# A change to a kernel

A Trainium2 kernel in raw Bass. Each change is traced through the code before it is run; then its result is given, and at the end why.

## The inputs

From the reference program:

~~~python
D_MODEL = 1024
BATCH = 1
SEQ = 256
DEPTH = 1
RMS_EPS = 1e-6
NEG_BIG = -1e30
TINY = 1e-20
HG_HEADS = 4
HG_DK = 128
HG_DV = 128
HG_CHUNK = 64
MOBA_HEADS = 4
MOBA_DH = 128
MOBA_BLOCK = 256
MOBA_TOPK = 3
MOBA_Q_CHUNK = 32
DSA_HEADS = 4
DSA_DH = 128
DSA_KV_RANK = 256
IDX_HEADS = 8
IDX_DIM = 64
DSA_TOPK_MAX = 256
DSA_Q_BLOCK = 128
REL_BUCKETS = 32
REL_MAX_DIST = 2048
N_BRANCH = 3
D_FF = ((8 * D_MODEL // 3 + 255) // 256) * 256
HG_W = HG_HEADS * HG_DV
MOBA_W = MOBA_HEADS * MOBA_DH
DSA_W = DSA_HEADS * DSA_DH
IN_SIZES = (HG_HEADS * HG_DK, HG_HEADS * HG_DK, HG_W, HG_W,
            MOBA_W, MOBA_W, MOBA_W,
            DSA_W, DSA_KV_RANK,
            IDX_HEADS * IDX_DIM, IDX_DIM, IDX_HEADS,
            N_BRANCH * D_MODEL)
IN_WIDTH = sum(IN_SIZES)
kernel_name = 'hybrid_hgrn2_moba_dsa_gated_block'
_drawn_inputs = setup_inputs
def setup_inputs(seed: int = 0) -> dict:
    key = jax.random.key(seed)
    ks = jax.random.split(key, 24)
    f32 = jnp.float32
    def nrm(k, shape, scale):
        return jax.random.normal(k, shape, f32) * scale
    def gain(k, shape):
        return 1.0 + 0.05 * jax.random.normal(k, shape, f32)
    return {
        'x': nrm(ks[0], (BATCH, SEQ, D_MODEL), 1.0),
        'w_in': nrm(ks[1], (DEPTH, D_MODEL, IN_WIDTH), D_MODEL ** -0.5),
        'pre_mix_norm': gain(ks[2], (DEPTH, D_MODEL)),
        'post_mix_norm': gain(ks[3], (DEPTH, D_MODEL)),
        'pre_ffn_norm': gain(ks[4], (DEPTH, D_MODEL)),
        'post_ffn_norm': gain(ks[5], (DEPTH, D_MODEL)),
        'hg_lb_logits': nrm(ks[6], (DEPTH, HG_HEADS * HG_DK), 0.5),
        'hg_norm_w': gain(ks[7], (DEPTH, HG_DV)),
        'dsa_kv_norm': gain(ks[8], (DEPTH, DSA_KV_RANK)),
        'dsa_w_uk': nrm(ks[9], (DEPTH, DSA_KV_RANK, DSA_HEADS, DSA_DH), DSA_KV_RANK ** -0.5),
        'dsa_w_uv': nrm(ks[10], (DEPTH, DSA_KV_RANK, DSA_HEADS, DSA_DH), DSA_KV_RANK ** -0.5),
        'idx_k_norm_w': gain(ks[11], (DEPTH, IDX_DIM)),
        'idx_k_norm_b': nrm(ks[12], (DEPTH, IDX_DIM), 0.02),
        'rel_bias': nrm(ks[13], (REL_BUCKETS, MOBA_HEADS + DSA_HEADS), 0.5),
        'w_branch_a': nrm(ks[14], (DEPTH, HG_W, D_MODEL), HG_W ** -0.5),
        'w_branch_b': nrm(ks[15], (DEPTH, MOBA_W, D_MODEL), MOBA_W ** -0.5),
        'w_branch_c': nrm(ks[16], (DEPTH, DSA_W, D_MODEL), DSA_W ** -0.5),
        'w_out': nrm(ks[17], (DEPTH, D_MODEL, D_MODEL), D_MODEL ** -0.5),
        'w_ffn_in': nrm(ks[18], (DEPTH, D_MODEL, 2 * D_FF), D_MODEL ** -0.5),
        'w_ffn_out': nrm(ks[19], (DEPTH, D_FF, D_MODEL), D_FF ** -0.5),
    }
def setup_inputs(seed=0):
    import zlib
    import numpy as np
    out = dict(_drawn_inputs(seed))
    spreads = {}
    factors = {'dsa_kv_norm': 2.813, 'hg_norm_w': 3.543}
    for name, (base, spread) in spreads.items():
        noise = np.random.default_rng([zlib.crc32(name.encode()), seed]).standard_normal(out[name].shape)
        drawn = base * np.exp(spread * noise) if base else spread * noise
        out[name] = __import__('jax').numpy.asarray(drawn.astype(out[name].dtype))
    for name, factor in factors.items():
        out[name] = (out[name] * factor).astype(out[name].dtype)
    return out
~~~

## The kernel

This version passes the check below. Parts that the changes do not touch are left out, as marked.

~~~python
from contextlib import ExitStack
import concourse.bass as bass
import numpy as np
from concourse import mybir
F32 = mybir.dt.float32
F32R = mybir.dt.float32r
U8 = mybir.dt.uint8
ALU = mybir.AluOpType
ACT = mybir.ActivationFunctionType
AX = mybir.AxisListType
P = 128
D = 1024
S = 256
TT = S // P
KT = D // P
H = 4
HW = H * P
# ... lines 18 to 27 left out
BUCKETS, TW, SKEW = 32, 384, 16
# ... lines 29 to 46 left out
BLOCKS = plan_blocks()
BLOCK = {n: b for b, (n, _, _) in enumerate(BLOCKS)}
def plan_units():
    units = []
    for b, (name, n, w) in enumerate(BLOCKS):
        if name == "out0":
            units += [(b + c, kt + k, w) for kt in (0, n // 2) for c in range(2) for k in range(0, n // 2, 2)]
        elif name != "out1":
            units += [(b, kt, w) for kt in range(0, n, 2)]
        if name == "dq":
            units += [(BLOCK["uk"], 0, HW), (BLOCK["uv"], 0, HW)]
    return units[:-2]
UNITS = plan_units()
OFFSETS = [int(v) for v in np.cumsum([0] + [P * 2 * w for _, _, w in UNITS])]
LAST_UNIT = {BLOCKS[b][0]: u for u, (b, _, _) in enumerate(UNITS)}
# ... lines 62 to 67 stand in the diff
NSTRIP = P // STRIP
IN_STRIP = [w for w in LEVELS if 2 * w <= STRIP]
HALF_STRIP = STRIP // 2
N_MASKS = len(IN_STRIP) * HALF_STRIP
JOBS = (["hT00", "hT10", "hT01", "hT11", "rel", "ckvT", "iqT0", "iqT1", "kc0", "kc1", "vc0", "vc1", "ikT"]
        + [f"ix{i}" for i in range(6)] + ["dqT0", "dqT1", "hfT0", "hfT1", "hqT0", "hqT1",
                                          "diag", "L1", "dl0", "dl1", "dl2", "L2", "L4", "L8", "mqT0", "mqT1", "L16",
# ... lines 75 to 81 left out
def bias_runs():
    n = np.arange(S)
    half = BUCKETS // 2
    nf = np.maximum(n, half).astype(np.float32)
    large = half + (np.log(nf / half) / np.log(2048 / half) * (BUCKETS - half)).astype(np.int32)
    return np.where(n < half, n, np.minimum(large, BUCKETS - 1))
def constants():
# ... lines 89 to 92 left out
    hot = np.zeros((BUCKETS + 1, TW), np.float32)
    bucket = bias_runs()
    for m in range(TW):
        dist = S - 1 - m
        hot[bucket[dist] if dist >= 0 else BUCKETS, m] = 1.0
    return eye, np.ascontiguousarray(strips), hot
COLS = {"pre_mix": (0, 8), "lb": (8, 12), "kv_norm": (12, 14), "ik_w": (14, 15), "ik_b": (15, 16)}
NCOLS = 16
def build_block(nc, w_stream, x_in, cols_in, eye_in, levels_in, hot_in, rel_in,
                hg_norm, post_mix, pre_ffn, post_ffn, out):
    ctx = ExitStack()
    with ctx:
        def sb(name, shape, dt=F32, stack=ctx):
            return stack.enter_context(nc.sbuf_tensor(name, shape, dt))
        def sem(name):
            return ctx.enter_context(nc.semaphore(name))
        ring = ExitStack()
        raw = sb("raw", [P, RING, 1024], stack=ring)
        ring.close()
        wl = sb("wl", [P, RING, 1024], F32R)
        wh = sb("wh", [P, SPLIT, 1024], F32R)
        hTh = sb("hTh", [P, KT, S], F32R)
        hTl = sb("hTl", [P, KT, S], F32R)
        eye = sb("eye", [P, P])
        cols = sb("cols", [P, NCOLS])
# ... lines 118 to 121 left out
        yh = [sb(f"yh{b}", [P, H, S], F32R) for b in range(3)]
        yl = [sb(f"yl{b}", [P, H, S], F32R) for b in range(3)]
# ... lines 124 to 129 left out
        ckvT = sb("ckvT", [P, RT, S], stack=early)
        ikT = sb("ikT", [P, S], stack=early)
        ckvh, ckvl = yh[0][:, 0:RT], yl[0][:, 0:RT]
        hqT = sb("hqT", [P, H, S], stack=early)
        iqT = hqT
        kT = sb("kT", [P, H, S], stack=early)
        pre = sb("pre", [P, H, S], stack=early)
        qp = sb("qp", [P, H, S], stack=early)
        near = sb("near", [P, H * TT, STRIP], stack=early)
        tri = sb("tri", [P, H, TW], stack=early)
        qT = sb("qT", [P, H, S], stack=early)
        kcT = sb("kcT", [P, H, S], stack=early)
# ... lines 142 to 145 left out
        bias = sb("bias", [P, 2 * H, S], stack=early)
        prob = sb("prob", [P, H * TW], stack=early)
        probT = sb("probT", [P, H * TW], stack=early)
        rel = sb("rel", [BUCKETS + 1, 2 * H], stack=early)
# ... lines 150 to 153 left out
        hot = work[0:BUCKETS + 1]
# ... lines 155 to 166 left out
        mTh = sb("mTh", [P, KT, S], F32R, stack=merging)
        mTl = sb("mTl", [P, KT, S], F32R, stack=merging)
        merged = sb("merged", [P, TT, D], stack=merging)
        h2 = sb("h2", [P, TT, D], stack=merging)
        mow = sb("mow", [P, TT, D], stack=merging)
        merging.close()
        fT_h = sb("fTh", [P, FT, S], F32R, stack=late)
        fT_l = sb("fTl", [P, FT, S], F32R, stack=late)
        late.close()
        bank = [ctx.enter_context(nc.psum_tensor(f"bank{b}", [P, 512], F32)) for b in range(8)]
# ... lines 177 to 183 stand in the diff
        bank_read = [sem(f"bank_read{b}") for b in range(8)]
        x_loaded = [[sem(f"x_loaded{t}{c}") for c in range(2)] for t in range(TT)]
        eye_loaded, cols_loaded = sem("eye_loaded"), sem("cols_loaded")
        rel_loaded, post_loaded, hgn_loaded = sem("rel_loaded"), sem("post_loaded"), sem("hgn_loaded")
        x1_loaded, lvl_loaded = sem("x1_loaded"), sem("lvl_loaded")
        lb_ready, gates_scaled, sums_inverted = sem("lb_ready"), sem("gates_scaled"), sem("sums_inverted")
        tri_zeroed, tri_near = sem("tri_zeroed"), sem("tri_near")
        rel_row, rel_stored, bias_loaded = sem("rel_row"), sem("rel_stored"), sem("bias_loaded")
        act_step, dve_step, pool_step = sem("act_step"), sem("dve_step"), sem("pool_step")
        names = """
            ckv_high ckv_low ckv_ready down_mean down_rstd down_squares exp_done fT_high final_ready
            gates_ready h2_high h2_input h2_rstd hT_high hT_ready hg_sig ik_ready ik_rstd ik_squares
            lat_rstd lat_squares lb_delta level_built logits_max mT_high merged o_rstd o_squares
# ... lines 197 to 199 left out
        s = {n: sem(n) for n in names}
        def block_bank(name, t):
            n = BLOCK[name]
            return 2 * (n % 2) + t, n // 2
# ... lines 204 to 206 left out
        def wait_block(eng, name, t):
            b, n = block_bank(name, t)
            eng.wait_ge(bank_full[b], n + 1)
            return bank[b]
        def wait_job(eng, name):
            b, n = job_bank(name)
            eng.wait_ge(bank_full[b], n + 1)
            return bank[b]
        def block_read(name, t):
            b, n = block_bank(name, t)
            return bank_read[b], n + 1
        def job_read(name):
            b, n = job_bank(name)
            return bank_read[b], n + 1
        def after_job(eng, name):
            eng.wait_ge(*job_read(name))
        def after_block(eng, name):
            eng.wait_ge(*block_read(name, TT - 1))
        def wait_unit_used(eng, u):
            b, kt, _ = UNITS[u]
            name, n_kt, _ = BLOCKS[b]
            if kt + 2 == n_kt:
# ... lines 229 to 232 left out
            else:
                eng.wait_ge(unit_used, NOT_LAST[u])
        X_SS, X_RS, LAT_SS, LAT_RS, IK_MEAN, IK_SS, IK_RS = 0, 2, 4, 6, 8, 10, 12
        LB, OML, ONE = 16, 20, 24
# ... lines 237 to 241 left out
        def col(name, i=0):
            a = COLS[name][0] + i
            return cols[:, a:a + 1]
        def stat(i, n=1):
            return st[:, i:i + n]
        tri3 = tri[:]
        prob3 = prob[:].rearrange("p (h k) -> p h k", h=H)
        probT3 = probT[:].rearrange("p (h k) -> p h k", h=H)
        lvl3 = lvl[:].rearrange("p (l k) -> p l k", l=len(IN_STRIP))
        tri4 = tri[:].rearrange("p h (a k) -> p h a k", k=P)
        def half_kt(ap, t, j):
            return ap[:, 4 * j:4 * j + 4, t * P:(t + 1) * P]
        def heads(ap, n=H):
# ... lines 255 to 260 stand in the diff
            x_rows = x_in.rearrange("o (t p) d -> p (o t) d", p=P)
# ... lines 262 to 278 stand in the diff
                    sp.dma_start(scratch.rearrange("(h p m) -> h p m", h=2 * H, p=SKEW), rows).then_inc(rel_stored, 16)
                if BIAS_LOAD <= u < BIAS_LOAD + P // SKEW:
                    if u == BIAS_LOAD:
                        sp.wait_ge(rel_stored, 16)
                    q = (u - BIAS_LOAD) * SKEW
                    skewed = bass.AP(scratch.tensor, P - 1 - q, [[TW - 1, SKEW], [SKEW * TW, 2 * H], [1, S]])
                    sp.dma_start(bias[q:q + SKEW], skewed).then_inc(bias_loaded, 16)
                if u == FIRST_UNIT["branch11"] - 1:
                    sp.wait_ge(s["merged"], 4)
                    sp.dma_start(x1[:], x_rows).then_inc(x1_loaded, 16)
                    sp.dma_start(wf, pre_ffn.to_broadcast([P, D])).then_inc(x1_loaded, 16)
                if u == LAST_UNIT["down0"]:
                    sp.wait_ge(s["x1_ready"], TT)
                    sp.dma_start(post[:], post_ffn.to_broadcast([P, D])).then_inc(post_loaded, 16)
            y_rows = out.rearrange("o (t p) d -> p (o t) d", p=P)
            for t in range(TT):
                for c in range(2):
                    sl = slice(c * 512, (c + 1) * 512)
                    sp.wait_ge(s["final_ready"], 2 * t + c + 1)
                    sp.dma_start(y_rows[:, t, sl], mo[:, t, sl]).then_inc(s["stored"], 16)
            sp.wait_ge(s["stored"], 16 * 2 * TT)
        @block.scalar
        def _(act):
            last = [None]
            n_steps = [0]
            next_unit = [0]
            def did(ins, semaphore=None, value=None):
                if semaphore is None:
                    n_steps[0] += 1
                    semaphore, value = act_step, n_steps[0]
                ins.then_inc(semaphore, 1)
                last[0] = (semaphore, value)
            def settle():
                act.wait_ge(*last[0])
            def high_until(u_end):
# ... lines 314 to 347 stand in the diff
                    act.wait_ge(x_loaded[t][c], 16)
                    if t or c:
                        settle()
                    did(act.activation(relu[:, c], x0[:, t, c * 512:(c + 1) * 512], ACT.Square,
                                       accum_out=stat(OUT_P + 2 * t + c)), s["x_squares"], 2 * t + c + 1)
            act.wait_ge(s["lb_delta"], 1)
            did(act.activation(stat(ONE, H), stat(ONE, H), ACT.Exp), s["one_exp"], 1)
            high_until(7)
            def stage_copy(name, slot, w, src_units):
                high_until(src_units)
                act.wait_ge(s["x_rstd"], 1)
                for t in range(TT):
                    ps = wait_block(act, name, t)
                    did(act.activation(stage[:, slot, t, 0:w], ps[:, 0:w], ACT.Copy, scale=stat(X_RS + t)), *block_read(name, t))
# ... lines 362 to 366 left out
            def copy_jobs(jobs, dst):
                for i, name in enumerate(jobs):
                    ps = wait_job(act, name)
                    did(act.activation(dst(i), ps[:, 0:512], ACT.Copy), *job_read(name))
            def flat(ap, i):
                return ap[:, 2 * i:2 * i + 2, :].rearrange("p h t -> p (h t)")
            high_until(12)
            after_job(act, "ckvT")
            did(act.activation(ckvh, ckvT[:], ACT.Copy), s["ckv_high"], 1)
            high_until(13)
            copy_jobs(["iqT0"], lambda i: flat(iqT, 0))
            high_until(15)
# ... lines 379 to 381 left out
            high_until(18)
            copy_jobs(["vc0", "vc1"], lambda i: vc[:, i, :])
            for i in range(6):
                high_until(19 + i // 2)
# ... lines 386 to 388 left out
                did(act.activation(relu[:, i % 2], ps[:, 0:512], ACT.Relu, scale=DI ** -0.5), *job_read(f"ix{i}"))
            stage_copy("hf", 0, 512, 21)
            high_until(22)
            copy_jobs(["dqT0", "dqT1"], lambda i: flat(qT, i))
            high_until(24)
            for i in range(2):
                ps = wait_job(act, f"hfT{i}")
                did(act.activation(flat(pre, i), ps[:, 0:512], ACT.Sigmoid))
                did(act.activation(flat(kT, i), ps[:, 0:512], ACT.Sigmoid, scale=-1.0), *job_read(f"hfT{i}"))
            act.wait_ge(lb_ready, 1)
            settle()
            for h in range(H):
                did(act.activation(kT[:, h], kT[:, h], ACT.Copy, scale=stat(OML + h)))
                did(act.activation(pre[:, h], pre[:, h], ACT.Identity, bias=stat(LB + h), scale=stat(OML + h)), gates_scaled, h + 1)
            wait_job(act, "ikT")
            stage_copy("hq", 1, 512, 25)
            high_until(27)
# ... lines 406 to 417 left out
            def probT_copy(jobs):
                for i, name in enumerate(jobs):
                    ps = wait_job(act, name)
                    did(act.activation(probT[:, 512 * i:512 * (i + 1)], ps[:, 0:512], ACT.Copy), *job_read(name))
            def y_high(jobs, b, k):
                for i, name in enumerate(jobs):
                    ps = wait_job(act, name)
                    did(act.activation(flat(yh[b], i), ps[:, 0:512], ACT.Copy), s["y_high"], 2 * k + i + 1)
            def tokens(name, dst, units):
                high_until(units)
                for t in range(TT):
                    ps = wait_block(act, name, t)
                    did(act.activation(dst[:, t, :], ps[:, 0:512], ACT.Copy, scale=stat(X_RS + t)), *block_read(name, t))
            def normalise(k):
                act.wait_ge(sums_inverted, k + 1)
                for t in range(TT):
                    for h in range(H):
                        row = prob3[:, h, 0:P] if t == 0 else prob3[:, h, P:TW]
                        ins = act.activation(row, row, ACT.Copy, scale=stat(RCP + 8 * k + t * H + h))
# ... lines 437 to 440 left out
            def spread_near():
                act.wait_ge(tri_zeroed, 1)
                after_job(act, "L16")
                for n in range(NSTRIP):
                    sl = slice(n * STRIP, (n + 1) * STRIP)
                    did(act.activation(tri4[sl, :, 0:3:2, sl], near[sl].rearrange("p (h t) k -> p h t k", t=TT), ACT.Copy), tri_near, n + 1)
# ... lines 447 to 473 left out
            def gates(i, c):
                b = BRANCHES[i]
                name = f"gate{b}{c}"
                high_until(LAST_UNIT[name] + 4)
                if c:
                    after_block(act, f"branch{b}0")
                for t in range(TT):
                    ps = wait_block(act, name, t)
                    did(act.activation(sig[:, b, t], ps[:, 0:512], ACT.Sigmoid, scale=stat(X_RS + t)), *block_read(name, t))
            gates(0, 0)
            high_until(51)
# ... lines 485 to 487 left out
            high_until(54)
            y_high(["yaT0", "yaT1"], 0, 2)
            gates(2, 0)
            high_until(FIRST_UNIT[f"gate{BRANCHES[0]}1"] + 5)
            for j in range(2):
                ps = wait_job(act, f"mT{j}")
                did(act.activation(flat(mTh, j), ps[:, 0:512], ACT.Copy), s["mT_high"], j + 1)
# ... lines 495 to 497 left out
            high_until(LAST_UNIT["branch01"] + 6)
            for j in range(2, 4):
                ps = wait_job(act, f"mT{j}")
                did(act.activation(flat(mTh, j), ps[:, 0:512], ACT.Copy), s["mT_high"], j + 1)
            def out_squares(t, c):
                ps = wait_block(act, f"out{c}", t)
                settle()
                did(act.activation(tmp[:, c], ps[:, 0:512], ACT.Square, scale=ROOT, accum_out=stat(OUT_P + 2 * t + c)), s["out_squares"], 2 * t + c + 1)
            def h2_high(t):
                for j in range(2):
                    ps = wait_job(act, f"h2T{t}{j}")
                    did(act.activation(half_kt(hTh, t, j), heads(ps[:]), ACT.Copy), s["h2_high"], 2 * t + j + 1)
            high_until(FIRST_UNIT["fg0"] + 1)
# ... lines 511 to 514 left out
            high_until(FIRST_UNIT["fg0"] + 3)
            out_squares(1, 1)
            h2_high(1)
            high_until(FIRST_UNIT["fg0"] + 5)
# ... lines 519 to 522 left out
            def silu(name, j, w):
# ... lines 524 to 526 left out
                for t in range(TT):
                    ps = wait_block(act, name, t)
                    ins = act.activation(fg[:, j % 2, t, 0:w], ps[:, 0:w], ACT.Silu, scale=stat(X1_RS + t))
# ... lines 530 to 533 left out
            def f_high(j, n):
                for i in range(2 * j, 2 * j + n):
                    ps = wait_job(act, f"fT{i}")
                    did(act.activation(fT_h[:, 2 * i:2 * i + 2, :].rearrange("p k t -> p (k t)"), ps[:, 0:512], ACT.Copy),
                        s["fT_high"], i + 1)
            for j in range(5):
                if j:
                    high_until(LAST_UNIT[f"fu{j - 1}"] + 6)
                    f_high(j - 1, 2)
                high_until(LAST_UNIT[f"fg{j}"] + 4)
                silu(f"fg{j}", j, 512)
            high_until(LAST_UNIT["fu4"] + 6)
            f_high(4, 2)
            high_until(LAST_UNIT["fgu"] + 4)
            silu("fgu", 5, 256)
            high_until(LAST_UNIT["fgu"] + 7)
            f_high(5, 1)
            for c in range(2):
                high_until(LAST_UNIT[f"down{c}"] + 4)
                for t in range(TT):
                    ps = wait_block(act, f"down{c}", t)
                    settle()
                    did(act.activation(tmp[:, t], ps[:, 0:512], ACT.Square, scale=ROOT, accum_out=stat(DN_P + 2 * t + c)),
                        s["down_squares"], 2 * c + t + 1)
        @block.vector
        def _(dve):
            last = [None]
            n_steps = [0]
            next_unit = [0]
            def did(ins, semaphore=None, value=None):
                if semaphore is None:
                    n_steps[0] += 1
                    semaphore, value = dve_step, n_steps[0]
                ins.then_inc(semaphore, 1)
                last[0] = (semaphore, value)
            def settle():
                if last[0] is not None:
                    dve.wait_ge(*last[0])
            def low_until(u_end):
# ... lines 573 to 606 stand in the diff
            did(dve.tensor_tensor(stat(X_SS, 2), parts[:, :, 0], parts[:, :, 1], ALU.add), s["out_sums"], 1)
            low_until(5)
            dve.wait_ge(s["one_exp"], 1)
            did(dve.reciprocal(stat(OML, H), stat(ONE, H)))
            settle()
            did(dve.tensor_tensor(stat(OML, H), stat(OML, H), stat(ONE, H), ALU.mult))
            settle()
            did(dve.tensor_tensor(stat(LB, H), stat(OML, H), stat(OML, H), ALU.subtract))
            settle()
            did(dve.tensor_scalar(stat(OML, H), stat(LB, H), -1.0, 1.0, ALU.mult, ALU.add), lb_ready, 1)
            low_until(6)
            ps = wait_job(dve, "rel")
            did(dve.tensor_copy(rel8, ps[0:2 * H, 0:TW]), *job_read("rel"))
            low_until(9)
            dve.wait_ge(s["lat_rstd"], 1)
            for t in range(TT):
                did(dve.tensor_scalar(stage[:, 0, t, 0:RK], stage[:, 0, t, 0:RK], stat(LAT_RS + t), None, ALU.mult),
# ... lines 624 to 626 left out
            a = COLS["kv_norm"][0]
            did(dve.tensor_tensor(ckvT[:], heads(ps[:], RT), cols[:, a:a + RT].rearrange("p (k o) -> p k o", o=1).to_broadcast([P, RT, S]), ALU.mult),
                *job_read("ckvT"))
            low_until(12)
            dve.wait_ge(s["ckv_high"], 1)
            did(dve.tensor_tensor(ckvl, ckvT[:], ckvh.bitcast(F32), ALU.subtract), s["ckv_low"], 1)
# ... lines 633 to 636 left out
            did(dve.tensor_scalar(stat(IK_MEAN, 2), stat(IK_MEAN, 2), -1.0 / DI, None, ALU.mult))
# ... lines 638 to 640 left out
            did(dve.tensor_scalar(iws[:], stage[:, 1, :, 256 + DI:256 + DI + NI], NI ** -0.5, None, ALU.mult))
            settle()
            did(dve.tensor_tensor(ikn[:, :, 0:DI], ikc[:], ikc[:], ALU.mult))
# ... lines 644 to 648 left out
            for t in range(TT):
                for c in range(2):
                    did(dve.tensor_scalar(ikn[:, t, c * DI:(c + 1) * DI], ikc[:, t], stat(IK_RS + t), None, ALU.mult),
# ... lines 652 to 654 left out
            did(dve.tensor_scalar(ikT[:], ps[:, 0:S], col("ik_w"), col("ik_b"), ALU.mult, ALU.add), *job_read("ikT"))
# ... lines 656 to 658 left out
            def add_heads(i):
                after_job(dve, f"ix{i}")
# ... lines 661 to 663 left out
                for k, h in enumerate(its_heads):
                    part = relu[:, i % 2, k * w:(k + 1) * w]
                    settle()
                    if h == 0:
                        ins = dve.tensor_scalar(row, part, iws[:, t, h:h + 1], None, ALU.mult)
                    else:
                        ins = dve.scalar_tensor_tensor(out=row, in0=part, scalar=iws[:, t, h:h + 1], in1=row, op0=ALU.mult, op1=ALU.add)
# ... lines 671 to 678 left out
            def diagonal():
                eye_s = strips[:, N_MASKS:].rearrange("p (o k) -> p o k", o=1).to_broadcast([P, H * TT, STRIP])
                ps = wait_job(dve, "diag")
                did(dve.tensor_tensor(near[:], heads(ps[:, 0:H * S // NSTRIP], H * TT), eye_s, ALU.mult), *job_read("diag"))
            def level(i):
                w = LEVELS[i]
                ps = wait_job(dve, f"L{w}")
                if w in IN_STRIP:
                    settle()
                    g = STRIP // (2 * w)
                    mask = lvl3[:, i, :].rearrange("p (o g k) -> p o g k", o=1, k=w).to_broadcast([P, H * TT, g, w])
                    upper = near[:].rearrange("p c (g two k) -> p c g two k", two=2, k=w)[:, :, :, 1, :]
                    src = ps[:, 0:H * TT * HALF_STRIP].rearrange("p (c g k) -> p c g k", c=H * TT, k=w)
                    did(dve.copy_predicated(upper, mask, src), *job_read(f"L{w}"))
# ... lines 693 to 695 left out
                for j in range(0, P, 2 * w):
                    src = ps[j:j + w, 0:H * TT * w].rearrange("p (h t k) -> p h t k", h=H, t=TT)
                    ins = dve.tensor_copy(tri4[j:j + w, :, 0:3:2, j + w:j + 2 * w], src)
                    if j + 2 * w < P:
                        did(ins)
                did(ins, *job_read(f"L{w}"))
            dve.wait_ge(s["score_ready"], 2)
            for r in range(NKEEP // 8):
                src = score if r == 0 else work
# ... lines 705 to 723 left out
            def logits(pre_, k, head0):
                for i in range(3):
                    ps = wait_job(dve, f"{pre_}l{i}")
                    if i == 0:
                        bs = bias[:, head0:head0 + H, P:S]
                        dst = prob3[:, :, 0:P]
                        src = heads(ps[:])
                    else:
# ... lines 732 to 734 left out
                        src = heads(ps[:], 2)
# ... lines 736 to 846 left out
            def weigh(t, c):
                sl = slice(c * 512, (c + 1) * 512)
                ps = wait_block(dve, f"out{c}", t)
                dve.wait_ge(s["out_squares"], 2 * t + c + 1)
                did(dve.tensor_tensor(mow[:, t, sl], ps[:], pw[:, sl], ALU.mult))
                if c == 0:
                    did(dve.tensor_tensor(mo[:, t, sl], ps[:], post[:, sl], ALU.mult), *block_read(f"out{c}", t))
            def second_input(t):
# ... lines 855 to 860 left out
                for c in range(2):
                    sl = slice(c * 512, (c + 1) * 512)
                    did(dve.scalar_tensor_tensor(out=h2[:, t, sl], in0=mow[:, t, sl], scalar=stat(OUT_RS + t), in1=h2[:, t, sl],
                                                 op0=ALU.mult, op1=ALU.add), s["h2_input"], 2 * t + c + 1)
            def h2_low(t):
                for j in range(2):
                    ps = wait_job(dve, f"h2T{t}{j}")
                    dve.wait_ge(s["h2_high"], 2 * t + j + 1)
                    did(dve.tensor_tensor(half_kt(hTl, t, j), heads(ps[:]), half_kt(hTh, t, j).bitcast(F32), ALU.subtract),
                        *job_read(f"h2T{t}{j}"))
# ... lines 871 to 878 left out
            for t in range(TT):
                did(dve.tensor_tensor(mo[:, t, 512:D], wait_block(dve, "out1", t)[:], post[:, 512:D], ALU.mult), *block_read("out1", t))
            low_until(FIRST_UNIT["fg0"] + 5)
            for t in range(TT):
                settle()
                did(dve.scalar_tensor_tensor(out=x1[:, t], in0=mo[:, t], scalar=stat(OUT_RS + t), in1=x1[:, t],
                                             op0=ALU.mult, op1=ALU.add), s["x1_ready"], t + 1)
            def up(name, j, w, off):
# ... lines 887 to 892 left out
                for t in range(TT):
                    ps = wait_block(dve, name, t)
                    settle()
                    did(dve.scalar_tensor_tensor(out=fa[:, j % 2, t, 0:w], in0=ps[:, off:off + w], scalar=stat(X1_RS + t),
                                                 in1=fg[:, j % 2, t, 0:w], op0=ALU.mult, op1=ALU.mult), *block_read(name, t))
            def f_low(j, n):
                for i in range(2 * j, 2 * j + n):
                    ps = wait_job(dve, f"fT{i}")
                    dve.wait_ge(s["fT_high"], i + 1)
                    did(dve.tensor_tensor(fT_l[:, 2 * i:2 * i + 2, :].rearrange("p k t -> p (k t)"), ps[:, 0:512],
                                          fT_h[:, 2 * i:2 * i + 2, :].rearrange("p k t -> p (k t)").bitcast(F32), ALU.subtract),
                        *job_read(f"fT{i}"))
# ... lines 905 to 916 left out
            low_until(len(UNITS))
            dve.wait_ge(post_loaded, 32)
            for c in range(2):
                for t in range(TT):
                    sl = slice(c * 512, (c + 1) * 512)
# ... lines 922 to 929 left out
                    did(dve.tensor_tensor(mo[:, t, sl], ps[:], post[:, sl], ALU.mult))
                    if c:
                        dve.wait_ge(s["down_rstd"], t + 1)
                        settle()
                        for k in range(2):
                            sk = slice(k * 512, (k + 1) * 512)
                            did(dve.scalar_tensor_tensor(out=mo[:, t, sk], in0=mo[:, t, sk], scalar=stat(DN_RS + t), in1=x1[:, t, sk],
                                                         op0=ALU.mult, op1=ALU.add), s["final_ready"], 2 * t + k + 1)
        @block.gpsimd
        def _(pool):
            last = [None]
            n_steps = [0]
            def did(ins, semaphore=None, value=None):
                if semaphore is None:
                    n_steps[0] += 1
                    semaphore, value = pool_step, n_steps[0]
                ins.then_inc(semaphore, 1)
                last[0] = (semaphore, value)
            def settle():
                pool.wait_ge(*last[0])
            did(pool.memset(rel[BUCKETS:BUCKETS + 1, :], NEG), rel_row, 1)
# ... lines 951 to 957 stand in the diff
            def rstd(dst, src, n, count, done, value=1):
                settle()
                did(pool.tensor_scalar(stat(RMS_TMP, n), stat(src, n), 1.0 / count, EPS, ALU.mult, ALU.add))
                settle()
                did(pool.tensor_tensor(stat(dst, n), stat(RMS_TMP, n), stat(HALF, n), ALU.pow), done, value)
            pool.wait_ge(s["out_sums"], 1)
# ... lines 964 to 974 left out
            after_job(pool, "hqT1")
# ... lines 976 to 978 left out
            did(pool.tensor_tensor(qp[:], hqT[:], pre[:], ALU.mult), s["level_built"], 1)
            for i, w in enumerate(LEVELS):
                g = H * S // (2 * w)
                k_lo, _ = halves(kT[:], w)
                _, q_up = halves(qp[:], w)
# ... lines 984 to 986 left out
                did(pool.tensor_tensor(k_lo, k_lo, f_up.to_broadcast([P, g, w]), ALU.mult))
                did(pool.tensor_tensor(q_up, q_up, f_lo.to_broadcast([P, g, w]), ALU.mult), s["level_built"], i + 2)
                if w < LEVELS[-1]:
                    settle()
                    did(pool.tensor_tensor(f_up, f_up, f_lo, ALU.mult))
            pool.wait_ge(s["o_sums"], 2)
            rstd(O_RS, O_SS, 8, P, s["o_rstd"])
            def root(dst, src, done, value):
                did(pool.tensor_tensor(stat(dst), stat(src), stat(HALF), ALU.pow), done, value)
# ... lines 996 to 1004 left out
        def _(pe):
            next_unit = [0]
            next_job = [0]
            def begin(name):
                assert JOBS[next_job[0]] == name, (JOBS[next_job[0]], name)
# ... lines 1010 to 1013 left out
                return bank[b]
            def end(name, ins):
                ins.then_inc(bank_full[job_bank(name)[0]], 1)
            def lhs_of(name):
                if name.startswith("branch"):
                    b = int(name[6])
                    return yh[b], yl[b]
                if name.startswith("out"):
                    return mTh, mTl
                if name.startswith("down"):
# ... lines 1024 to 1037 stand in the diff
                bk, n = block_bank(name, t)
                if kt0 == 0 and n:
# ... lines 1040 to 1047 stand in the diff
                        ins = pe.matmul(bank[bk][:, 0:w], lhs[:, kt, t * P:(t + 1) * P], rhs[:, k], start=first, stop=final)
                if kt0 + 2 == n_kt:
                    ins.then_inc(bank_full[bk], 1)
                elif t == TT - 1:
                    ins.then_inc(unit_used, 1)
            def units(u_end):
                while next_unit[0] <= u_end:
                    for t in range(TT):
                        products(next_unit[0], t)
                    next_unit[0] += 1
            def units_by_tile(u_end):
                for t in range(TT):
                    for u in range(next_unit[0], u_end + 1):
                        products(u, t)
                next_unit[0] = u_end + 1
            def transposes(name, sources):
                ps = begin(name)
                for i, src in enumerate(sources):
                    ins = pe.transpose(ps[:, i * P:(i + 1) * P], src, eye[:])
                end(name, ins)
            def tiles(src, h0=None):
                return [src[:, t, (h0 + k) * P:(h0 + k + 1) * P] for k in range(2) for t in range(TT)]
            def input_transposes(t, j):
                pe.wait_ge(x_loaded[t][j], 16)
# ... lines 1072 to 1093 stand in the diff
            products(2, 1)
            next_unit[0] = 3
            units(4)
            pe.wait_ge(rel_loaded, 32)
            pe.wait_ge(rel_row, 1)
            ps = begin("rel")
            end("rel", pe.matmul(ps[0:2 * H, 0:TW], rel[:], hot, start=True, stop=True))
# ... lines 1101 to 1109 left out
            u = next_unit[0]
            wait_weights(u)
            for i in range(2):
                ps = begin(f"kc{i}")
                for k in range(2):
                    h = 2 * i + k
                    for r in range(RT):
                        for w_, c_ in ((wh, ckvh), (wl, ckvh), (wh, ckvl)):
                            at = r * HW + h * P
                            ins = pe.matmul(ps[:, k * S:(k + 1) * S], w_[:, u % (SPLIT if w_ is wh else RING), at:at + P], c_[:, r, :],
                                            start=r == 0 and w_ is wh and c_ is ckvh, stop=r == RT - 1 and c_ is ckvl)
# ... lines 1121 to 1123 left out
            for t in range(TT):
                ps = begin(f"vc{t}")
                for r in range(RT):
                    for c_, w_ in ((ckvh, wh), (ckvh, wl), (ckvl, wh)):
                        ins = pe.matmul(ps[:], c_[:, r, t * P:(t + 1) * P], w_[:, u % (SPLIT if w_ is wh else RING), r * HW:(r + 1) * HW],
                                        start=r == 0 and w_ is wh and c_ is ckvh, stop=r == RT - 1 and c_ is ckvl)
                end(f"vc{t}", ins)
            next_unit[0] = u + 1
# ... lines 1132 to 1134 left out
            after_job(pe, "iqT1")
            after_job(pe, "ikT")
# ... lines 1137 to 1156 left out
            def logits(kind):
                for i in range(3):
                    ps = begin(f"{kind}l{i}")
                    for k in range(H if i == 0 else 2):
                        h = k if i == 0 else 2 * (i - 1) + k
                        t, w = (0, P) if i == 0 else (1, S)
# ... lines 1163 to 1167 left out
            def values(kind, v):
                for i in range(2):
                    ps = begin(f"{kind}O{i}")
                    for k in range(2):
                        h = 2 * i + k
                        pe.matmul(ps[:, k * S:(k + 1) * S], v[:, 0, h * P:(h + 1) * P], probT3[:, h, 0:S], start=True, stop=False)
                        ins = pe.matmul(ps[:, k * S + P:(k + 1) * S], v[:, 1, h * P:(h + 1) * P], probT3[:, h, S:TW], start=False, stop=True)
# ... lines 1175 to 1181 left out
            after_job(pe, "hqT1")
            pe.wait_ge(s["gates_ready"], 1)
            ps = begin("diag")
            for c, h, t in tokens_of:
                for j in range(0, P, STRIP):
                    at = slice(t * P + j, t * P + j + STRIP)
                    ins = pe.matmul(ps[j:j + STRIP, c * STRIP:(c + 1) * STRIP], kT[:, h, at], hqT[:, h, at], start=True, stop=True)
            end("diag", ins)
            def level(i):
# ... lines 1191 to 1193 left out
                for c, h, t in tokens_of:
                    if w in IN_STRIP:
                        for j in range(0, P, STRIP):
                            at = slice(t * P + j, t * P + j + STRIP)
# ... lines 1198 to 1335 left out
    for b, kt, w in UNITS:
# ... lines 1337 to 1345 left out
        elif name in ("uk", "uv"):
# ... lines 1347 to 1359 left out
def kernel(x, w_in, pre_mix_norm, post_mix_norm, pre_ffn_norm, post_ffn_norm, hg_lb_logits, hg_norm_w, dsa_kv_norm,
# ... lines 1361 to 1370 left out
    eye, levels, hot = constants()
# ... lines 1372 to 1390 left out
~~~

## The check

Each version is built for the chip and then run in the instruction-level simulator with its race detector on. The run must end, and the outputs must be finite and agree with the reference within bounds. A version can fail by a data race, a semaphore race, a deadlock, NaN or inf, wrong values, a read of memory that it has not written, or a refusal by the build. The simulator fills memory that was never written with NaN and refuses most reads of bytes that still belong to an earlier tile. The race detector takes semaphore waits and drains, with what follows from them, as order. Queue order serves between TensorE's matmuls and transposes, except in the row-tile case below; on another engine it does not order a compute instruction's write after an earlier compute instruction's read, whatever the distance. It also counts as data races, when nothing orders them, two engines on one PSUM bank and 32-partition quadrant, reads included; two matmuls from different row tiles of one tiling mode into one bank and quadrant; and two Pool instructions in which different Q7 cores both read or both write the same 16 partitions, the cores being counted from each operand's start partition. A wait on an engine's compute instruction covers its earlier compute instructions. Most reads of SBUF or PSUM bytes last written under another tensor's name are refused, padding included.

## Change 1, to the kernel above

~~~diff
--- before.py
+++ after.py
@@ -62,6 +62,8 @@
 FIRST_UNIT = {BLOCKS[b][0]: u for u, (b, _, _) in reversed(list(enumerate(UNITS)))}
 NOT_LAST = list(int(v) for v in np.cumsum([kt + 2 != BLOCKS[b][1] for b, kt, _ in UNITS]))
 RING, SPLIT = 10, 6
+EARLY = 2
+FIRST_PAIRS = [(0, 0), (1, 0), (0, 1), (1, 1)]
 BIAS_STORE, BIAS_LOAD = 14, 18
 LEVELS = [1, 2, 4, 8, 16, 32, 64]
 STRIP = 32
@@ -177,7 +179,8 @@
         scratch = nc.dram_tensor("bias_scratch", [2 * H * SKEW * TW], F32, kind="Internal").ap()
         raw_loaded = [sem(f"raw_loaded{i}") for i in range(RING)]
         half_high, half_low = sem("half_high"), sem("half_low")
-        warm_set, hT_low = sem("warm_set"), sem("hT_low")
+        half_loaded = [[sem(f"half_loaded{u}{k}") for k in range(2)] for u in range(EARLY)]
+        warm_set, hT_low, pair_scaled = sem("warm_set"), sem("hT_low"), sem("pair_scaled")
         high_done, low_done, unit_used = sem("high_done"), sem("low_done"), sem("unit_used")
         half_set = sem("half_set")
         bank_full = [sem(f"bank_full{b}") for b in range(8)]
@@ -255,6 +258,12 @@
             return ap.rearrange("p (h k) -> p h k", h=n)
         def inp(t, j):
             return tmp[:, j] if t == 0 else probT[:, 512 * j:512 * (j + 1)]
+        def first_pair(ap, n):
+            t, j = FIRST_PAIRS[n]
+            return ap[:, 2 * j:2 * j + 2, t * P:(t + 1) * P]
+        def first_scaled(n):
+            t, j = FIRST_PAIRS[n]
+            return heads(inp(t, 0), H)[:, 2 * j:2 * j + 2]
         block = ctx.enter_context(nc.Block())
         @block.sync
         def _(sp):
@@ -262,17 +271,29 @@
             def x_half(t, c):
                 sl = slice(c * 512, (c + 1) * 512)
                 sp.dma_start(x0[:, t, sl], x_rows[:, t, sl]).then_inc(x_loaded[t][c], 16)
+            def half_unit(u, k):
+                w = UNITS[u][2]
+                src = w_stream[OFFSETS[u]:OFFSETS[u + 1]].rearrange("(p n) -> p n", p=P)
+                sl = slice(k * w, (k + 1) * w)
+                sp.dma_start(raw[:, u, sl], src[:, sl]).then_inc(half_loaded[u][k], 16)
             x_half(0, 0)
+            half_unit(0, 0)
+            x_half(1, 0)
+            half_unit(0, 1)
+            half_unit(1, 0)
+            half_unit(1, 1)
+            x_half(0, 1)
+            x_half(1, 1)
             for u, (b, kt, w) in enumerate(UNITS):
+                if u < EARLY:
+                    continue
                 if u >= RING:
                     wait_unit_used(sp, u - RING)
                 src = w_stream[OFFSETS[u]:OFFSETS[u + 1]].rearrange("(p n) -> p n", p=P)
                 sp.dma_start(raw[:, u % RING, 0:2 * w], src).then_inc(raw_loaded[u % RING], 16)
-                if u == 0:
-                    x_half(1, 0)
-                if u == 1:
-                    x_half(0, 1)
-                    x_half(1, 1)
+                if u == EARLY:
+                    sp.dma_start(hot, hot_in).then_inc(rel_loaded, 16)
+                    sp.dma_start(rel[0:BUCKETS, :], rel_in).then_inc(rel_loaded, 16)
                 if u == BIAS_STORE:
                     after_job(sp, "rel")
                     rows = rel8.rearrange("h (o m) -> h o m", o=1).to_broadcast([2 * H, SKEW, TW])
@@ -314,34 +335,47 @@
                 while next_unit[0] <= min(u_end, len(UNITS) - 1):
                     u = next_unit[0]
                     w = UNITS[u][2]
-                    act.wait_ge(raw_loaded[u % RING], 16 * (u // RING + 1))
+                    assert u >= EARLY
+                    act.wait_ge(raw_loaded[u % RING], 16 * (u // RING + (u % RING >= EARLY)))
                     if u >= SPLIT:
                         wait_unit_used(act, u - SPLIT)
-                    a = w if u == 0 else 0
-                    did(act.activation(wh[:, u % SPLIT, a:2 * w], raw[:, u % RING, a:2 * w], ACT.Copy), high_done, u + 1)
+                    did(act.activation(wh[:, u % SPLIT, 0:2 * w], raw[:, u % RING, 0:2 * w], ACT.Copy), high_done, u + 1 - EARLY)
                     next_unit[0] += 1
+            act.dma_start(cols[:], cols_in).then_inc(cols_loaded, 16)
             act.dma_start(eye[:], eye_in).then_inc(eye_loaded, 16)
-            act.dma_start(cols[:], cols_in).then_inc(cols_loaded, 16)
             act.wait_ge(half_set, 1)
             did(act.activation(stat(ZERO), stat(HALF), ACT.Exp))
-            act.dma_start(hot, hot_in).then_inc(rel_loaded, 16)
-            act.dma_start(rel[0:BUCKETS, :], rel_in).then_inc(rel_loaded, 16)
             def input_high(n, t, j):
                 after_job(act, f"hT{t}{j}")
                 did(act.activation(half_kt(hTh, t, j), heads(inp(t, j)), ACT.Copy), s["hT_high"], n)
-            act.wait_ge(raw_loaded[0], 16)
-            did(act.activation(wh[:, 0, 0:512], raw[:, 0, 0:512], ACT.Copy), half_high, 1)
-            input_high(1, 0, 0)
-            high_until(1)
-            input_high(2, 1, 0)
-            input_high(3, 0, 1)
+            def half_high_part(u, k):
+                w = UNITS[u][2]
+                sl = slice(k * w, (k + 1) * w)
+                act.wait_ge(half_loaded[u][k], 16)
+                did(act.activation(wh[:, u, sl], raw[:, u, sl], ACT.Copy), half_high, 2 * u + k + 1)
+            def first_high(n):
+                t, j = FIRST_PAIRS[n]
+                if j:
+                    after_job(act, f"hT{t}0")
+                else:
+                    act.wait_ge(pair_scaled, n + 1)
+                did(act.activation(first_pair(hTh, n), first_scaled(n), ACT.Copy), s["hT_high"], n + 1)
+            half_high_part(0, 0)
+            first_high(0)
+            half_high_part(0, 1)
+            first_high(1)
+            half_high_part(1, 0)
+            first_high(2)
+            half_high_part(1, 1)
+            first_high(3)
+            next_unit[0] = EARLY
+            input_high(5, 0, 1)
             high_until(2)
-            input_high(4, 1, 1)
+            input_high(6, 1, 1)
             high_until(3)
             act.dma_start(strips[:], levels_in).then_inc(lvl_loaded, 16)
             act.dma_start(hgn[:], hg_norm.to_broadcast([P, P])).then_inc(hgn_loaded, 16)
             act.dma_start(post[:], post_mix.to_broadcast([P, D])).then_inc(post_loaded, 16)
-            act.wait_ge(s["hT_ready"], 2)
             act.wait_ge(hT_low, 1)
             for t in range(TT):
                 for c in range(2):
@@ -573,34 +607,55 @@
                 while next_unit[0] <= min(u_end, len(UNITS) - 1):
                     u = next_unit[0]
                     w = UNITS[u][2]
-                    a = w if u == 0 else 0
-                    dve.wait_ge(high_done, u + 1)
-                    did(dve.tensor_tensor(wl[:, u % RING, a:2 * w], raw[:, u % RING, a:2 * w],
-                                          wh[:, u % SPLIT, a:2 * w].bitcast(F32), ALU.subtract), low_done, u + 1)
+                    assert u >= EARLY
+                    dve.wait_ge(high_done, u + 1 - EARLY)
+                    did(dve.tensor_tensor(wl[:, u % RING, 0:2 * w], raw[:, u % RING, 0:2 * w],
+                                          wh[:, u % SPLIT, 0:2 * w].bitcast(F32), ALU.subtract), low_done, u + 1 - EARLY)
                     next_unit[0] += 1
             def flat(ap, i):
                 return ap[:, 2 * i:2 * i + 2, :].rearrange("p h t -> p (h t)")
-            did(dve.memset(qp[:], 1.0), warm_set, 1)
+            did(dve.memset(qp[:, 0], 1.0), warm_set, 1)
             dve.wait_ge(cols_loaded, 16)
-            a, b_ = COLS["lb"]
-            did(dve.tensor_tensor(stat(ONE, H), cols[:, a:b_], cols[:, a:b_], ALU.subtract), s["lb_delta"], 1)
             def scale_input(t, j):
                 ps = wait_job(dve, f"hT{t}{j}")
                 w4 = cols[:, 4 * j:4 * j + 4].rearrange("p (k o) -> p k o", o=1).to_broadcast([P, 4, P])
                 did(dve.tensor_tensor(heads(inp(t, j)), heads(ps[:]), w4, ALU.mult), *job_read(f"hT{t}{j}"))
-            def low_input(t):
-                dve.wait_ge(s["hT_high"], t + 1)
-                did(dve.tensor_tensor(half_kt(hTl, t, 0), heads(inp(t, 0)), half_kt(hTh, t, 0).bitcast(F32), ALU.subtract),
-                    s["hT_ready"], t + 1)
-            scale_input(0, 0)
-            dve.wait_ge(half_high, 1)
-            did(dve.tensor_tensor(wl[:, 0, 0:512], raw[:, 0, 0:512], wh[:, 0, 0:512].bitcast(F32), ALU.subtract), half_low, 1)
-            low_input(0)
-            low_until(1)
-            scale_input(1, 0)
+            def half_low_part(u, k):
+                w = UNITS[u][2]
+                sl = slice(k * w, (k + 1) * w)
+                dve.wait_ge(half_high, 2 * u + k + 1)
+                did(dve.tensor_tensor(wl[:, u, sl], raw[:, u, sl], wh[:, u, sl].bitcast(F32), ALU.subtract), half_low, 2 * u + k + 1)
+            def first_low(n):
+                dve.wait_ge(s["hT_high"], n + 1)
+                did(dve.tensor_tensor(first_pair(hTl, n), first_scaled(n), first_pair(hTh, n).bitcast(F32), ALU.subtract), s["hT_ready"], n + 1)
+            def scale_pair(n):
+                t, j = FIRST_PAIRS[n]
+                ps = wait_job(dve, f"hT{t}0")
+                w2 = cols[:, 2 * j:2 * j + 2].rearrange("p (k o) -> p k o", o=1).to_broadcast([P, 2, P])
+                ins = dve.tensor_tensor(first_scaled(n), heads(ps[:, j * S:(j + 1) * S], 2), w2, ALU.mult)
+                if j:
+                    did(ins, *job_read(f"hT{t}0"))
+                else:
+                    did(ins, pair_scaled, n + 1)
+            scale_pair(0)
+            half_low_part(0, 0)
+            first_low(0)
+            scale_pair(1)
+            half_low_part(0, 1)
+            first_low(1)
+            scale_pair(2)
+            half_low_part(1, 0)
+            first_low(2)
+            scale_pair(3)
+            half_low_part(1, 1)
+            first_low(3)
+            next_unit[0] = EARLY
             scale_input(0, 1)
-            low_input(1)
+            low_until(2)
             scale_input(1, 1)
+            low_until(3)
+            a, b_ = COLS["lb"]
+            did(dve.tensor_tensor(stat(ONE, H), cols[:, a:b_], cols[:, a:b_], ALU.subtract), s["lb_delta"], 1)
             low_until(4)
             dve.wait_ge(s["x_squares"], 4)
             parts = stat(OUT_P, 4).rearrange("p (t c) -> p t c", c=2)
@@ -951,7 +1006,7 @@
             settle()
             did(pool.memset(stat(HALF, 8), -0.5), half_set, 1)
             for t in range(TT):
-                pool.wait_ge(s["hT_high"], t + 3)
+                pool.wait_ge(s["hT_high"], t + 5)
                 did(pool.tensor_tensor(half_kt(hTl, t, 1), heads(inp(t, 1)), half_kt(hTh, t, 1).bitcast(F32), ALU.subtract),
                     hT_low, t + 1)
             did(pool.memset(tri[:], 0.0), tri_zeroed, 1)
@@ -1024,14 +1079,12 @@
                     return fT_h, fT_l
                 return hTh, hTl
             def wait_weights(u):
-                pe.wait_ge(low_done, u + 1)
+                pe.wait_ge(low_done, u + 1 - EARLY)
             def products(u, t):
                 b, kt0, w = UNITS[u]
                 name, n_kt, _ = BLOCKS[b]
                 high, low = lhs_of(name)
-                if (u, t) == (0, 0):
-                    pe.wait_ge(half_low, 1)
-                elif t == 0:
+                if t == 0:
                     wait_weights(u)
                 rh = wh[:, u % SPLIT, 0:2 * w].rearrange("p (k n) -> p k n", k=2)
                 rl = wl[:, u % RING, 0:2 * w].rearrange("p (k n) -> p k n", k=2)
@@ -1040,8 +1093,6 @@
                     pe.wait_ge(bank_read[bk], n)
                 for k in range(2):
                     kt = kt0 + k
-                    if (u, t, k) == (0, 0, 1):
-                        wait_weights(0)
                     for lhs, rhs in ((high, rh), (high, rl), (low, rh)):
                         first = kt == 0 and lhs is high and rhs is rh
                         final = kt == n_kt - 1 and lhs is low
@@ -1072,22 +1123,35 @@
                 transposes(f"hT{t}{j}", [x0[:, t, (4 * j + k) * P:(4 * j + k + 1) * P] for k in range(4)])
             def warm(n):
                 for _ in range(n):
-                    pe.matmul(bank[3][:, 0:P], qp[:, 0, 0:P], qp[:, 1, 0:P], start=True, stop=True)
+                    pe.matmul(bank[3][:, 0:P], qp[:, 0, 0:P], qp[:, 0, P:S], start=True, stop=True)
+            def early_products(u, k):
+                b, kt0, w = UNITS[u]
+                kt = kt0 + k
+                high, low = (a[:, u, k * w:(k + 1) * w] for a in (wh, wl))
+                pe.wait_ge(half_high, 2 * u + k + 1)
+                for t in range(TT):
+                    ps = bank[block_bank(BLOCKS[b][0], t)[0]]
+                    at = slice(t * P, (t + 1) * P)
+                    pe.wait_ge(s["hT_ready"], FIRST_PAIRS.index((t, u)) + 1)
+                    pe.matmul(ps[:, 0:w], hTh[:, kt, at], high, start=kt == 0, stop=False)
+                    pe.matmul(ps[:, 0:w], hTl[:, kt, at], high, start=False, stop=False)
+                    if t == 0:
+                        pe.wait_ge(half_low, 2 * u + k + 1)
+                    ins = pe.matmul(ps[:, 0:w], hTh[:, kt, at], low, start=False, stop=False)
+                if k:
+                    ins.then_inc(unit_used, 1)
             pe.wait_ge(warm_set, 1)
-            warm(6)
+            warm(7)
             pe.wait_ge(eye_loaded, 16)
             input_transposes(0, 0)
-            warm(4)
-            pe.wait_ge(s["hT_ready"], 1)
-            products(0, 0)
             input_transposes(1, 0)
+            early_products(0, 0)
+            early_products(0, 1)
             input_transposes(0, 1)
-            products(1, 0)
+            early_products(1, 0)
             input_transposes(1, 1)
-            pe.wait_ge(s["hT_ready"], 2)
-            products(0, 1)
-            products(1, 1)
-            next_unit[0] = 2
+            early_products(1, 1)
+            next_unit[0] = EARLY
             pe.wait_ge(hT_low, 1)
             products(2, 0)
             pe.wait_ge(hT_low, 2)
~~~

### Trace

1. The diff, hunk by hunk.
 - Constants: `EARLY = 2`, `FIRST_PAIRS`.
 - Semaphores: four `half_loaded`, plus `pair_scaled`.
 - Helpers: `first_pair` (slices of hTh/hTl), `first_scaled` (slices of `inp(t, 0)`, so tmp or probT).
 - SP: units 0 and 1 load as halves, `x_half(1, 0)` now goes before the second half of unit 0, `hot` and `rel` loads move here from ACT.
 - ACT: `high_done` is shifted by EARLY and the `raw_loaded` target altered; new half and pair copies; the `hT_ready` wait before the squares goes.
 - DVE: `low_done` shifted, `qp` memset halved, pair scaling from banks of jobs hT00/hT10, `lb_delta` moved later.
 - Pool: `hT_high` target t+3 becomes t+5.
 - PE: `wait_weights` shifted, the unit 0 special cases go, `early_products` added, warm operands and counts changed.

2. Weight loads. `half_unit(u, k)` writes `raw[:, u, k*w:(k+1)*w]`. The old code paired `a = w` with the fixed range 0:512, so w is 512 for unit 0 and the two halves fill 1024 columns. Later units use `16 * (u // RING + (u % RING >= EARLY))`: u=2 gives 16; u=10 gives 16, the first increment of `raw_loaded[0]`; u=11 gives 16; u=12 gives 32; u=20 gives 32, after the loads of 10 and 20. Every count matches its increments. Each half has its own semaphore, so no two DMAs in flight mix there.

3. raw and wl. `ring.close()` right after `raw` lets `wl` be placed over it. Can a half be overwritten before ACT has read it? `half_low_part` waits `half_high >= 2u+k+1`, set by the ACT copy of that same half, then reads raw and writes wl over the same columns, element by element. The other half is untouched. PE reads the bytes as wl, written as wl. Unit 10's load waits `unit_used` for unit 0.

4. `unit_used`. Units 0 and 1 are kt 0 and 2 of the first block, and NOT_LAST is 1 and 2. `early_products` increments once per unit, at k=1 on the t=1 low matmul: 1 after unit 0, 2 after unit 1. ACT's u=6 writes wh slot 0 after `unit_used >= 1`. The Trainium skill's tensor engine page says matmuls start and complete in program order, so that covers all reads of unit 0. DVE's read of wh slot 0 is covered too, because PE had waited `half_low` 2.

5. Shifted counts. ACT's u=2 sets `high_done` 1; DVE waits 2+1-2=1 and sets `low_done` 1; PE waits 1. At u=3 each is 2, and the last unit keeps the same offset on all three. ACT and DVE both set `next_unit[0] = EARLY` before their first call, so the asserts hold.

6. First pairs. n=0..3 are (0,0), (1,0), (0,1), (1,1). `first_scaled(2)` is columns 256:512 of tmp[:, 0], read from ps columns 256:512, which hold transposes kt 2 and 3; `first_pair` writes kt 2:4 and the gain is cols 2:4. All are [128, 2, 128]. ACT's n=0,1 wait `pair_scaled` 1,2. n=2 waits the read of hT00, which `scale_pair(2)` alone signals; n=3 likewise for hT10. DVE's `first_low(n)` waits `hT_high` n+1, and ACT reached that only after the matching scale, so DVE's own read after write is ordered as well.

7. Deadlock search. PE transposes hT00 and hT10, then needs `half_high` 1, `hT_ready` 1, `half_low` 1 and `hT_ready` 2. DVE runs scale 0, half low 1, first low 0, scale 1, half low 2, first low 1. ACT runs half 1, pair 0, half 2, pair 1. Every wait points to an earlier item of another list or to a DMA without waits. For n=2, DVE's `scale_pair(2)` needs only the still full hT00 bank; ACT's half 3 precedes pair 2, and DVE's half low 3 follows that scale. PE then transposes hT01 before unit 1; DVE reads hT01 only after `first_low(3)`, on which PE does not depend in reverse. hT11 precedes `early_products(1, 1)`. The job order matches JOBS. No cycle appears.

8. Accumulation. kt runs 0,1,2,3. Only kt 0's hTh×high matmul has `start=True`, in the bank of t; all others accumulate. Unit 2 continues kt 4 without a start, and the ordinary `final` closes at kt 7. Each bank keeps one group. Warm-up matmuls write bank 3 only. Index (t, u) maps to `hT_ready` 1,2 for unit 0 and 3,4 for unit 1, which covers both kt of a pair. The low operand is waited on at t=0 and stays ready for t=1. DVE's reads are of job banks; the `job_bank` lines are left out, but this diff does not alter that allocation.

9. Removed `hT_ready` wait before the squares. ACT writes `relu[:, c]`; the lines defining it are left out. Could it share bytes with tmp, still read by `first_low`? Before the squares ACT passed `input_high(5, 0, 1)`, waiting for the read of hT01 by `scale_input(0, 1)`, which DVE issues after `first_low(3)`. A wait on that instruction covers all four first lows. The Pool read of tmp[:, 1] is covered by the kept `hT_low` 1. The removed wait is implied.

10. Pool. `hT_high` 5 is ACT's t=0, j=1 copy and 6 is t=1, j=1. Targets t+5 match, and ACT's copies follow the DVE scaling. PE's `products(2, 0)` after `hT_low` 1 therefore has hTh and hTl for kt 4..7 at t=0.

11. `lb_delta`. DVE issues it after `low_until(3)`, which needs `high_done` 2; ACT finishes `high_until(3)` before waiting `lb_delta`. DVE's `low_until(4)` needs `high_done` 3, which ACT gives in `high_until(7)` after the exp of ONE, already released. No cycle. The `cols_loaded` wait still precedes all uses.

12. `hot` and `rel`. Both loads add 16 to `rel_loaded` and PE waits 32, the full sum. Does dropping the `half_set` order before them matter? Pool's memset writes row 32 of rel, while the DMA writes rows 0..31, so they are disjoint, and PE waits `rel_row` separately. SP meets no wait before u=10, so these loads start freely.

13. Warm reads. `qp[:, 0]` is 256 columns set to 1.0; operands 0:P and P:S lie inside it. Later writes of qp by Pool follow `after_job(pool, "hqT1")`, a job PE produces after the warm matmuls. Five more semaphores are far from the skill's 256 on the printed count plus the names.

14. Weighing. The riskiest accesses are the squares after the removed wait, closed by `after_job(act, f"hT{t}{j}")` on hT01, and the in-place half splits, closed by `dve.wait_ge(half_high, 2 * u + k + 1)`. No fault was reached; unseen lines leave a small remainder. The forecast is a pass.

Verdict before the run: it passes the check (chance of passing: 88 in 100).

### Result

The version passed the check. It also gave the right result on a Trainium2 chip.

## Why change 1 passed

A near version failed with a data race:

~~~text
PsumBankConflict: PSUM bank conflict (core 0): DVE READ(bank4) and the earlier Activation READ(bank4) both use PSUM bank 4, partitions 0-31, and nothing orders them: the earlier instruction is Activation instruction #6 and engine DVE is only synchronized with Activation instructions through #5.
Prior Instruction I-391 : ACT Activation wait:S[bank_full4]>=1 out=[dt.float32r@hTh_set+256:[[2048, 128], [1, 128]]] in=[dt.float32@bank4_set+128:[[512, 128], [1, 128]], 0, dt.float32@cols_set+1:[[16, 128], [1, 1]], 0] func=ActivationFunctionType.Copy  update:S[hT_high]++1
[cut]
~~~

From that version to this one (the hunks that bear on the fault; 2 others are left out):

~~~diff
--- before.py
+++ after.py
@@ -64,5 +64,5 @@
 RING, SPLIT = 10, 6
 EARLY = 2
-FIRST_TILES = [(0, 0), (0, 1), (1, 0), (1, 1), (0, 2), (1, 2), (0, 3), (1, 3)]
+FIRST_PAIRS = [(0, 0), (1, 0), (0, 1), (1, 1)]
 BIAS_STORE, BIAS_LOAD = 14, 18
 LEVELS = [1, 2, 4, 8, 16, 32, 64]
@@ -181,5 +181,5 @@
         half_high, half_low = sem("half_high"), sem("half_low")
         half_loaded = [[sem(f"half_loaded{u}{k}") for k in range(2)] for u in range(EARLY)]
-        warm_set, hT_low = sem("warm_set"), sem("hT_low")
+        warm_set, hT_low, pair_scaled = sem("warm_set"), sem("hT_low"), sem("pair_scaled")
         high_done, low_done, unit_used = sem("high_done"), sem("low_done"), sem("unit_used")
         half_set = sem("half_set")
@@ -259,4 +259,10 @@
         def inp(t, j):
             return tmp[:, j] if t == 0 else probT[:, 512 * j:512 * (j + 1)]
+        def first_pair(ap, n):
+            t, j = FIRST_PAIRS[n]
+            return ap[:, 2 * j:2 * j + 2, t * P:(t + 1) * P]
+        def first_scaled(n):
+            t, j = FIRST_PAIRS[n]
+            return heads(inp(t, 0), H)[:, 2 * j:2 * j + 2]
         block = ctx.enter_context(nc.Block())
         @block.sync
@@ -349,24 +355,22 @@
                 did(act.activation(wh[:, u, sl], raw[:, u, sl], ACT.Copy), half_high, 2 * u + k + 1)
             def first_high(n):
-                t, kt = FIRST_TILES[n]
-                ps = wait_job(act, f"hT{t}0")
-                did(act.activation(hTh[:, kt, t * P:(t + 1) * P], ps[:, kt * P:(kt + 1) * P], ACT.Copy, scale=col("pre_mix", kt)), s["hT_high"], n + 1)
+                t, j = FIRST_PAIRS[n]
+                if j:
+                    after_job(act, f"hT{t}0")
+                else:
+                    act.wait_ge(pair_scaled, n + 1)
+                did(act.activation(first_pair(hTh, n), first_scaled(n), ACT.Copy), s["hT_high"], n + 1)
             half_high_part(0, 0)
-            act.wait_ge(cols_loaded, 16)
             first_high(0)
+            half_high_part(0, 1)
             first_high(1)
+            half_high_part(1, 0)
             first_high(2)
-            half_high_part(0, 1)
+            half_high_part(1, 1)
             first_high(3)
-            half_high_part(1, 0)
-            first_high(4)
-            first_high(5)
-            half_high_part(1, 1)
-            first_high(6)
-            first_high(7)
             next_unit[0] = EARLY
-            input_high(9, 0, 1)
+            input_high(5, 0, 1)
             high_until(2)
-            input_high(10, 1, 1)
+            input_high(6, 1, 1)
             high_until(3)
             act.dma_start(strips[:], levels_in).then_inc(lvl_loaded, 16)
@@ -623,23 +627,27 @@
                 did(dve.tensor_tensor(wl[:, u, sl], raw[:, u, sl], wh[:, u, sl].bitcast(F32), ALU.subtract), half_low, 2 * u + k + 1)
             def first_low(n):
-                t, kt = FIRST_TILES[n]
+                dve.wait_ge(s["hT_high"], n + 1)
+                did(dve.tensor_tensor(first_pair(hTl, n), first_scaled(n), first_pair(hTh, n).bitcast(F32), ALU.subtract), s["hT_ready"], n + 1)
+            def scale_pair(n):
+                t, j = FIRST_PAIRS[n]
                 ps = wait_job(dve, f"hT{t}0")
-                dve.wait_ge(s["hT_high"], n + 1)
-                at = slice(t * P, (t + 1) * P)
-                ins = dve.scalar_tensor_tensor(out=hTl[:, kt, at], in0=ps[:, kt * P:(kt + 1) * P], scalar=col("pre_mix", kt),
-                                               in1=hTh[:, kt, at].bitcast(F32), op0=ALU.mult, op1=ALU.subtract)
-                did(ins, s["hT_ready"], n + 1)
+                w2 = cols[:, 2 * j:2 * j + 2].rearrange("p (k o) -> p k o", o=1).to_broadcast([P, 2, P])
+                ins = dve.tensor_tensor(first_scaled(n), heads(ps[:, j * S:(j + 1) * S], 2), w2, ALU.mult)
+                if j:
+                    did(ins, *job_read(f"hT{t}0"))
+                else:
+                    did(ins, pair_scaled, n + 1)
+            scale_pair(0)
+            half_low_part(0, 0)
             first_low(0)
-            half_low_part(0, 0)
+            scale_pair(1)
+            half_low_part(0, 1)
             first_low(1)
+            scale_pair(2)
+            half_low_part(1, 0)
             first_low(2)
-            half_low_part(0, 1)
+            scale_pair(3)
+            half_low_part(1, 1)
             first_low(3)
-            half_low_part(1, 0)
-            first_low(4)
-            first_low(5)
-            half_low_part(1, 1)
-            first_low(6)
-            first_low(7)
             next_unit[0] = EARLY
             scale_input(0, 1)
~~~

The easiest place to break was the shared use of the first transposes in PSUM. The near version let both engines read them: ACT's `first_high` and DVE's `first_low` each read `ps` from `wait_job(..., f"hT{t}0")`.

DVE waited only for `hT_high` at `n + 1`, while ACT went on to the next tile of the same bank. The message names an ACT read of `bank4` at offset 128 with `cols` at 1, which is `first_high(1)`, tile (0, 1) of `FIRST_TILES`. DVE was synchronised only through instruction #5, so its read is likely `first_low(0)`; the part of the message printed here gives no DVE id.

The rule stands in the check and the message: two engines on one bank and 32-partition quadrant conflict, reads included. The Trainium skill's PSUM page measured that ScalarE-read against VectorE-read collision on trn2.

In this version DVE alone reads those transposes in PSUM, in `dve.tensor_tensor(first_scaled(n), heads(ps[:, j * S:(j + 1) * S], 2), w2, ALU.mult)`. ACT and `first_low` read `first_scaled(n)` in SBUF. ACT is held by `act.wait_ge(pair_scaled, n + 1)`, or by `after_job(act, f"hT{t}0")` for the second pairs. `first_low` waits `hT_high` as before, and an ACT read and a DVE read of the same SBUF bytes need no order. The chip run was also right.

The trace in hindsight. The forecast was right. Step 6 decided it: it found ACT on `pair_scaled` or `after_job` and the copies taken from `first_scaled`. It never stated that this keeps ACT off the transposes' PSUM bank, and step 14 called the squares and half splits riskiest, so the main risk was closed only in part.

Step 7 is false in "on which PE does not depend in reverse": `early_products(1, 0)` waits `hT_ready` 4, which `first_low(3)` increments. No cycle follows, because `first_low(3)` needs no PE work beyond the hT00 and hT10 transposes, which are issued before that wait.

Step 1 is false in "`qp` memset halved": `qp` is `[P, H, S]` with H = 4, so `qp[:, 0]` is a quarter of it. The verdict does not rest on this, and step 13 used the right 256 columns.

Steps 8 and 9 leaned on the left-out `job_bank` and `relu` lines. The pass settles these for the simulator run; the chip result adds only right values there.

To carry over. When a change lets ACT and DVE work on one matmul or transpose result in small pieces, check whether both read the same PSUM bank and quadrant unordered; a semaphore per piece does not order the next piece's read in that bank.
